# A change to a kernel

A Trainium2 kernel in Tile. Each change is traced through the code before it is run; then its result is given, and at the end why.

## The inputs

From the reference program:

~~~python
D_MODEL = 1024
BATCH = 1
SEQ = 256
DEPTH = 2
HEAD_DIM = 64
ROT_DIM = HEAD_DIM // 4
ROPE_THETA = 500000.0
BLOCK_Q = 128
NORM_EPS = 1e-6
N_EVEN = (DEPTH + 1) // 2
N_ODD = DEPTH // 2
A_HEADS = 8
A_KV_HEADS = 2
IDX_HEADS = 8
IDX_DIM = 32
IDX_ROT = IDX_DIM // 4
TOPK_MAX = 256
B_HEADS = 8
DILATED_PATTERNS = ((128, 1), (512, 4), (2048, 16))
EVEN_SPLITS = (A_HEADS * HEAD_DIM, A_KV_HEADS * HEAD_DIM, A_KV_HEADS * HEAD_DIM,
               IDX_HEADS * IDX_DIM, IDX_DIM, IDX_HEADS,
               B_HEADS * HEAD_DIM, B_HEADS * HEAD_DIM, B_HEADS * HEAD_DIM)
EVEN_IN = sum(EVEN_SPLITS)
EVEN_MIX = (A_HEADS + B_HEADS) * HEAD_DIM
C_HEADS = 8
C_NOPE = 64
C_ROPE = 32
C_V = 64
Q_LORA = 256
KV_LORA = 128
D_RNN = 512
RG_BLOCKS = 8
RG_BW = D_RNN // RG_BLOCKS
CONV_W = 4
RG_C = 8.0
ODD_SPLITS = (Q_LORA, KV_LORA, C_ROPE, D_RNN, D_RNN)
ODD_IN = sum(ODD_SPLITS)
ODD_MIX = C_HEADS * C_V + D_RNN
D_FF = 3584
N_EXPERTS = 8
TOP_K = 2
D_FF_EXPERT = 3584
~~~

The reference program's inputs, by name, type and shape:

~~~text
x: float32 [1, 256, 1024]
ev_norm_mix: float32 [1, 1024]
ev_w_in: float32 [1, 1024, 2600]
ev_w_out: float32 [1, 1024, 1024]
ev_norm_ffn: float32 [1, 1024]
ffn_w_gate: float32 [1, 1024, 3584]
ffn_w_up: float32 [1, 1024, 3584]
ffn_w_down: float32 [1, 3584, 1024]
od_norm_mix: float32 [1, 1024]
od_w_in: float32 [1, 1024, 1440]
mla_q_norm: float32 [1, 256]
mla_w_uq: float32 [1, 256, 768]
mla_kv_norm: float32 [1, 128]
mla_w_ukv: float32 [1, 128, 1024]
rg_conv_w: float32 [1, 4, 512]
rg_conv_b: float32 [1, 512]
rg_w_a: float32 [1, 8, 64, 64]
rg_b_a: float32 [1, 512]
rg_w_x: float32 [1, 8, 64, 64]
rg_b_x: float32 [1, 512]
rg_lambda: float32 [1, 512]
od_w_out: float32 [1, 1024, 1024]
od_norm_ffn: float32 [1, 1024]
moe_router: float32 [1, 1024, 8]
moe_w_gate: float32 [1, 8, 1024, 3584]
moe_w_up: float32 [1, 8, 1024, 3584]
moe_w_down: float32 [1, 8, 3584, 1024]
final_norm: float32 [1024]
~~~

## The kernel

This version passes the check below. Parts that the changes do not touch are left out, as marked.

~~~python
from contextlib import ExitStack
import numpy as np
import concourse.bass as bass
import concourse.tile as tile
from concourse import mybir
F32 = mybir.dt.float32
F32R = mybir.dt.float32r
BF16 = mybir.dt.bfloat16
I32 = mybir.dt.int32
AF = mybir.ActivationFunctionType
ALU = mybir.AluOpType
AXX = mybir.AxisListType.X
PSUM = bass.MemoryType.PSUM
P = 128
S = 256
NT = 2
D = 1024
KD = 8
FF = 3584
NC = 7
NE = 8
CAP = 128
EPS = 1e-6
NEG = -1e30
PICKED = -3e38
TOPK = 64
AHEAD = 3
# ... lines 28 to 34 stand in the diff
CE = {}
_o = 0
for _n, _w in (("ccA", 32), ("ssA", 32), ("ccI", 16), ("ssI", 16), ("cnt", 384), ("cb", 256)):
    CE[_n] = (_o, _o + _w)
    _o += _w
CE_W = _o
CB = {}
_o = 0
for _n, _w in (("idb", 128), ("tri", 128), ("mB", 256), ("low", 128), ("ones", 128)):
# ... lines 44 to 49 stand in the diff
               ("cbias", 4), ("ba", 4), ("bx", 4), ("lam", 4), ("rt", 64)):
    SV[_n] = (_o, _o + _w)
    _o += _w
SV_W = _o
def trunk(tc, I, out):
    nc = tc.nc
    ctx = ExitStack()
# ... lines 57 to 66 stand in the diff
        nc.sync.dma_start(cf, I["cf"])
        sv = glob.tile([P, SV_W], F32, name="sv")
        nc.sync.dma_start(xs[:, :, 512:1024], I["x"][1])
        nc.sync.dma_start(sv, I["sv"])
        cb = glob.tile([P, CB_W], BF16, name="cb")
        def c_f(n):
            return cf[:, CF[n][0]:CF[n][1]]
        def c_b(n):
            return cb[:, CB[n][0]:CB[n][1]]
        def c_s(n):
            return sv[:, SV[n][0]:SV[n][1]]
        idn = c_f("idn")
        sq = glob.tile([P, 512], BF16, name="sq")
        ones = glob.tile([P, P], F32, name="ones")
# ... lines 81 to 83 left out
        def pstile(w=512):
            return ps.tile([P, 512], F32, name="pst", tag="pst")[:, :w]
        def load(src, w, parts=1):
            t = rawp.tile([P, 4096], F32, name="raw", tag="raw")
            n = w // parts
            for i in range(0, w, n):
                nc.sync.dma_start(t[:, i:i + n], src[:, i:i + n])
            return t
        def behind(ins, prev):
            tc.add_manual_dep(ins.ins, prev.ins.name,
                              mybir.DependencyInfo(mybir.DependencyClass.NoSync, mybir.DependencyReason.DATA),
                              reason="order")
            return ins
        def carve(*shapes):
            t = rawp.tile([P, 4096], F32, name="raw", tag="raw")
            o, r = 0, []
            for sh in shapes:
                n = int(np.prod(sh))
                a = t[:, o:o + n]
                o += n
                names = "abcd"[:len(sh)]
                if len(sh) > 1:
                    a = a.rearrange(f"p ({' '.join(names)}) -> p {' '.join(names)}",
# ... lines 107 to 146 stand in the diff
                r = self.ready.pop(0)
                assert r[0].shape[-1] == w
                return r
        ws = Stream()
        for n, w in (("w_idx", 592), ("w_qa", 1024), ("w_kva", 1024), ("w_qb", 1024), ("w_kb", 1024), ("w_vb", 1024)):
            ws.chunk(I[n], [w] * (2 if n == "w_kva" else 4), 4 if n in ("w_idx", "w_qa") else 1)
        for n in range(2):
            ws.chunk(I["w_eo"][n], [1024] * 4)
        for c in range(NC + 1):
            if c < NC:
                ws.chunk(I["f_gu"][2 * c], [1024] * 4)
                ws.chunk(I["f_gu"][2 * c + 1], [1024] * 4)
            if c > 0:
                ws.chunk(I["f_d"][c - 1], [1024] * 4)
        ws.chunk(I["w_c"], [832] * 4)
        ws.chunk(I["w_xr"], [1024] * 4)
        ws.chunk(I["w_uqkv"], [768, 768, 1024])
# ... lines 164 to 175 stand in the diff
            for o, a, b, st, sp in group:
                ins.append(nc.tensor.matmul(o, a[0], b[0], start=st, stop=False))
                ins.append(nc.tensor.matmul(o, a[w], b[1 - w], start=False, stop=False))
            for o, a, b, st, sp in group:
                ins.append(nc.tensor.matmul(o, a[1 - w], b[w], start=False, stop=sp))
            if prev is not None:
                for i in ins:
                    behind(i, prev)
            return ins[-1]
# ... lines 185 to 204 left out
        def trans_split(src, ks, gain, H, L):
            for k0 in range(ks.start, ks.stop, 2):
                n = min(2, ks.stop - k0)
                pt = pstile().rearrange("p (k t) -> p k t", k=2)
                for k in range(n):
                    for tt in range(NT):
                        last = nc.tensor.transpose(pt[:, k, tt * P:(tt + 1) * P], src(k0 + k, tt), idn)
# ... lines 212 to 223 left out
        class Norm:
            def __init__(self, gain, pool=None, fp=None):
                self.gain, self.fp = gain, fp
                self.ss = tiny.tile([P, 2, NT], F32, name="ss", tag="ss")
                if fp is None:
                    self.H = pool.tile([P, KD, S], F32R, name="hTH", tag="hTH")
                    self.L = pool.tile([P, KD, S], F32R, name="hTL", tag="hTL")
            def half(self, n, squares=True):
                ks = range(4 * n, 4 * n + 4)
                def src(k, tt):
                    return xs[:, tt, k * P:(k + 1) * P]
                if self.fp is None:
                    last = trans_split(src, ks, self.gain, self.H, self.L)
                else:
                    for k in range(ks.start, ks.stop, 2):
                        pt = pstile().rearrange("p (k t) -> p k t", k=2)
                        for i in range(2):
                            for tt in range(NT):
                                last = nc.tensor.transpose(pt[:, i, tt * P:(tt + 1) * P], src(k + i, tt), idn)
# ... lines 243 to 249 left out
            def squares(self, n, prev=None):
                for tt in range(NT):
                    i = sumsq(xs[:, tt, n * 512:(n + 1) * 512], sq, self.ss[:, n, tt:tt + 1])
                    if prev is not None:
                        behind(i, prev)
# ... lines 255 to 316 left out
            def __init__(self, b, qT, kT, masks, va, cnt, o, pool, pairs=False):
                self.b, self.ns, self.w = b, b + 1, (b + 1) * P
                self.qT, self.kT, self.masks, self.va, self.cnt = qT, kT, masks, va, cnt
                self.o, self.pool, self.pairs = o, pool, pairs
            def scores(self):
                w = self.w
                sc = pb.tile([P, 2, 512], F32, name="pbt", tag="pbt")
# ... lines 324 to 333 left out
            def turn(self):
                self.pT = self.pool.tile([P, 2, 4, P], F32, name="pT", tag="pT")
                for st in range(self.ns):
                    tp = pstile().rearrange("p (h q) -> p h q", h=4)
                    for h in range(4):
                        nc.tensor.transpose(tp[:, h, :], self.e[:, h, st * P:(st + 1) * P], idn)
                    if self.cnt is None:
                        self.copy = nc.scalar.activation(self.pT[:, st], tp, AF.Copy)
                    else:
                        j = self.b + st
                        m = self.cnt[:, None, j * P:(j + 1) * P].to_broadcast([P, 4, P])
                        nc.vector.tensor_tensor(self.pT[:, st], tp, m, op=ALU.mult)
# ... lines 346 to 351 left out
                rc = tiny.tile([P, 4], F32, name="rc", tag="rc")
# ... lines 353 to 358 left out
        def attend(units, after, before={}):
# ... lines 360 to 371 left out
        def transposes(dst, blocks, rows=P):
# ... lines 373 to 379 left out
        hp = hs_.enter_context(tc.tile_pool(name="hp", bufs=1, reuse_waits="tile"))
        with ExitStack() as ph:
            ev = ph.enter_context(tc.tile_pool(name="ev", bufs=1, reuse_waits="tile"))
            ew = ph.enter_context(tc.tile_pool(name="ew", bufs=2, reuse_waits="tile"))
# ... lines 384 to 422 left out
                acc = ew.tile([P, S], F32, name="acc", tag="acc")
# ... lines 424 to 527 left out
        with ExitStack() as ph:
            ff = ph.enter_context(tc.tile_pool(name="ff", bufs=1, reuse_waits="tile"))
            fw = ph.enter_context(tc.tile_pool(name="fw", bufs=2, reuse_waits="tile"))
            hH, hL, rm = norm.H, norm.L, norm.rstd()
            rb = None
            y = []
            for n in range(2):
                y.append(pb.tile([P, NT, 512], F32, name=f"y{n}", tag="pbt"))
            def ff_down(c, aH, aL):
                for f in range(4):
                    wH, wL = ws.next(1024)
                    group = []
# ... lines 540 to 547 left out
            for c in range(NC):
                aH = fw.tile([P, 4, S], F32R, name="aH", tag="aH")
                aL = fw.tile([P, 4, S], F32R, name="aL", tag="aL")
                for f in range(4):
                    gu = pstile().rearrange("p (a t) -> p a t", a=2)
# ... lines 553 to 568 left out
            _, aH, aL = pend
            turned = None
            for n in range(2):
                m = slice(n * 512, (n + 1) * 512)
                for f in range(0, 4, 2):
                    wH, wL = ws.next(1024)
# ... lines 575 to 577 left out
                    for g in groups if f else [groups[0] + groups[1]]:
                        mm3(g, 1, turned)
                    if n == 1 and f == 0:
                        turned = norm.half(0)
                for tt in range(NT):
                    nc.vector.tensor_tensor(xs[:, tt, m], xs[:, tt, m], y[n][:, tt, :], op=ALU.add)
            norm.half(1)
# ... lines 585 to 590 stand in the diff
            cq, qf, kf = carve((NT, 416), (NT, 8, 96), (NT, 8, 96))
            gr, xr, cn, bdo = carve((4, S), (4, 3 + S), (NT, 384), (1024,))
            bd = bdo.rearrange("p (a j c) -> p a j c", a=2, j=4)
            nc.gpsimd.dma_start(bd, I["bd"])
            nc.gpsimd.memset(xr[:, :, 0:3], 0.0)
            hH, hL, rm = norm.H, norm.L, norm.rstd()
            def proj_ch(dst, hfs):
# ... lines 598 to 670 left out
            def gates():
                for g, dst in ((0, tr), (1, ti)):
                    for j2 in range(2):
                        pt = pstile().rearrange("p (a t) -> p a t", a=2)
                        for a in range(2):
                            j = j2 * 2 + a
                            nc.tensor.matmul(pt[:, a, :], bd[:, g, j, :], xc[:, j, :], start=True, stop=True)
                            nc.scalar.activation(dst[:, j, :], pt[:, a, :], AF.Tanh, scale=0.5,
                                                 bias=hb[:, g * 4 + j:g * 4 + j + 1])
                for j in range(4):
                    nc.scalar.activation(th[:, j, :], tr[:, j, :], AF.Tanh, scale=sp4[:, j:j + 1], bias=sp4[:, j:j + 1])
                for j in range(4):
                    nc.scalar.activation(av[:, j, :], tr[:, j, :], AF.Exp, scale=sm4[:, j:j + 1], bias=sm4[:, j:j + 1])
# ... lines 684 to 715 left out
            hnH = mo.tile([P, NT, D], F32R, name="hnH", tag="hnH")
            hnL = mo.tile([P, NT, D], F32R, name="hnL")
# ... lines 718 to 736 left out
            for a in (1, 0):
                for n in range(2):
                    for k0 in range(4 * a, 4 * a + 4, 2):
                        turned = None
                        if a == 0 and n == 1 and k0 == 2:
                            lps = pb.tile([P, 2, 512], F32, name="lps", tag="pbt")
                            turned = norm.half(0)
                        wH, wL = ws.next(1024)
                        group = []
# ... lines 746 to 751 left out
                        for g in ([group] if k0 != 2 or n == 0 else [group[0::NT], group[1::NT]]):
                            mm3(g, 1, turned)
                    if a == 0:
                        for tt in range(NT):
                            d = xs[:, tt, n * 512:(n + 1) * 512]
                            nc.vector.tensor_tensor(d, d, pts[n][tt], op=ALU.add)
            norm.half(1)
# ... lines 759 to 766 stand in the diff
            gate = mo.tile([P, NT, NE], F32, name="gate")
            den = mo.tile([P, NT], F32, name="den")
            two = mo.tile([P, NT, 8], F32, name="two")
            nc.vector.memset(two, 3.0e38)
            lg = mo.tile([P, NT, NE], F32, name="lg")
            nc.vector.tensor_copy(lg, lps[:, :, 0:NE])
            for tt in range(NT):
                nc.vector.max(top[:, tt, :], lg[:, tt, :])
            nc.vector.tensor_copy(two[:, :, 0:2], top[:, :, 0:2])
            for tt in range(NT):
# ... lines 777 to 796 stand in the diff
                nc.vector.scalar_tensor_tensor(nm, top[:, :, 0], -1.0, rm, op0=ALU.mult, op1=ALU.mult)
                for tt in range(NT):
                    r, b = rm[:, tt:tt + 1], nm[:, tt:tt + 1]
                    nc.scalar.activation(gate[:, tt, :], lg[:, tt, :], AF.Exp, bias=b, scale=r)
                    nc.scalar.activation(den[:, tt:tt + 1], top[:, tt, 1:2], AF.Exp, bias=b, scale=r)
                nc.vector.tensor_scalar(den, den, 1.0, None, op0=ALU.add)
# ... lines 803 to 898 stand in the diff
                for tt in range(NT):
                    sumsq(xs[:, tt, n * 512:(n + 1) * 512], sq, fss[:, tt, n:n + 1])
            def last_rstd():
# ... lines 902 to 965 stand in the diff
            cnt = nc.values_load(mci[0:1, 0:1], min_val=0, max_val=S)
            with tc.If(cnt > CAP):
                with tc.tile_pool(name="dr", bufs=1, space=bass.MemoryType.DRAM) as dr:
                    rd = dr.tile([NE, P, NT, 2], F32, name="rd")
                    for e in range(NE):
                        nc.sync.dma_start(rd[e], route[:, :, :, e])
                    with tc.For_i(0, NE, 1) as e:
# ... lines 973 to 997 stand in the diff
                    nc.vector.scalar_tensor_tensor(of[:, tt, c], xs[:, tt, c], fr[:, tt:tt + 1], gf[:, c],
                                                   op0=ALU.mult, op1=ALU.mult)
                    nc.sync.dma_start(out[0, tt * P:(tt + 1) * P, c], of[:, tt, c])
def _rope_table(rot):
    half = rot // 2
    inv = (1.0 / (np.float32(500000.0) ** (np.arange(half, dtype=np.float32) * np.float32(2.0 / rot)))).astype(np.float32)
    ang = (np.arange(S, dtype=np.float32)[:, None] * inv[None, :]).astype(np.float32)
# ... lines 1005 to 1008 left out
def _consts():
    import ml_dtypes
    cf = np.zeros((P, CF_W), np.float32)
    ce = np.zeros((P, CE_W), np.float32)
    cb = np.zeros((P, CB_W), np.float32)
    def put(n, v):
        if n in CF:
            cf[:, CF[n][0]:CF[n][1]] = v
        else:
            ce[:, CE[n][0]:CE[n][1]] = v
# ... lines 1019 to 1025 stand in the diff
        put("ss" + n, ss)
    d = np.arange(S)[:, None] - np.arange(S)[None, :]
    cnt = ((d >= 0) & (d <= 128)) * 1 + ((d >= 0) & (d <= 512) & (d % 4 == 0)) + ((d >= 0) & (d % 16 == 0))
    put("cnt", np.concatenate([cnt[0:P, 0:P].T, cnt[P:, 0:P].T, cnt[P:, P:].T], 1))
    tri = np.where(d[:P, :P] < 0, NEG, 0.0)
    put("cb", np.concatenate([np.zeros((P, P)), tri], 1))
    putb("idb", np.eye(P))
    putb("tri", tri)
# ... lines 1034 to 1040 stand in the diff
        k, n = w.shape
        return np.ascontiguousarray(w.reshape(k // P, P, n).transpose(1, 0, 2).reshape(P, -1))
    def ch(w):
        n = w.shape[1]
        return np.ascontiguousarray(
            w.reshape(KD, P, n // 512, 4, P).transpose(2, 1, 3, 0, 4).reshape(n // 512, P, 4096))
    def halves(w):
        return w.reshape(P, 4, 2, 512).transpose(0, 2, 1, 3).reshape(P, 4096)
    def col(v):
# ... lines 1050 to 1056 stand in the diff
    A["w_idx"] = kt(np.concatenate([qi, ki, wi], 1))
    A["w_qa"] = kt(qa.reshape(D, 8, 64)[:, perm].reshape(D, 512))
    A["w_kva"] = kt(np.concatenate([ka, va], 1))
    A["w_qb"], A["w_kb"], A["w_vb"] = kt(qb), kt(kb), kt(vb)
    wo = g["ev_w_out"][0]
    wo = np.concatenate([wo[:512].reshape(8, 64, D)[perm].reshape(512, D), wo[512:]], 0)
    A["w_eo"] = np.stack([kt(wo[:, :512]), kt(wo[:, 512:])])
    gu = np.stack([ch(g["ffn_w_gate"][0]), ch(g["ffn_w_up"][0])], 1).reshape(NC, 2, P, 2, 2, 1024)
# ... lines 1065 to 1093 left out
        A[n] = np.ascontiguousarray(
            g[k][0].reshape(NE, KD, P, NC, 512).transpose(0, 3, 2, 1, 4).reshape(NE, NC, P, 4096))
# ... lines 1096 to 1099 left out
def kernel(**inputs):
    import concourse.bacc as bacc
    from concourse.bass_utils import run_bass_kernel_spmd
    A = _layout(inputs)
    nc = bacc.Bacc("TRN2", target_bir_lowering=False, num_devices=1)
    I = {}
    arrays = {}
    for n, a in A.items():
        arrays["in_" + n] = np.ascontiguousarray(a)
        I[n] = nc.dram_tensor("in_" + n, a.shape, mybir.dt.from_np(a.dtype), kind="ExternalInput").ap()
# ... lines 1110 to 1114 left out
~~~

## The check

Each version is built for the chip and then run in the instruction-level simulator with its race detector on. The run must end, and the outputs must be finite and agree with the reference within bounds. A version can fail by a data race, a semaphore race, a deadlock, NaN or inf, wrong values, a read of memory that it has not written, or a refusal by the build. The simulator fills memory that was never written with NaN and refuses most reads of bytes that still belong to an earlier tile. Tile gives a tile its slot at its first write; tiles of one tag take their slots in the order in which the code first writes them, while other ready work may be reordered; a deadlock over slots is found when the kernel is built.

## Change 1, to the kernel above

~~~diff
--- before.py
+++ after.py
@@ -28,7 +28,7 @@
 DEBUG = {}
 CF = {}
 _o = 0
-for _n, _w in (("idn", 128), ("iota", 128), ("ccM", 64), ("ssM", 64)):
+for _n, _w in (("idn", 128), ("ccM", 64), ("ssM", 64)):
     CF[_n] = (_o, _o + _w)
     _o += _w
 CF_W = _o
@@ -44,6 +44,12 @@
     CB[_n] = (_o, _o + _w)
     _o += _w
 CB_W = _o
+CM = {}
+_o = 0
+for _n, _w in (("iota", 128), ("dG", 128), ("dS", 128), ("fold", 128)):
+    CM[_n] = (_o, _o + _w)
+    _o += _w
+CM_W = _o
 SV = {}
 _o = 0
 for _n, _w in (("g_em", 8), ("g_ef", 8), ("g_om", 8), ("g_of", 8), ("g_q", 2), ("g_kv", 1), ("cw", 16),
@@ -57,10 +63,11 @@
     with ctx:
         glob = ctx.enter_context(tc.tile_pool(name="glob", bufs=1))
         tiny = ctx.enter_context(tc.tile_pool(name="tiny", bufs=2))
-        rawp = ctx.enter_context(tc.tile_pool(name="rawp", bufs=6))
-        wp = ctx.enter_context(tc.tile_pool(name="wp", bufs=4))
         pb = ctx.enter_context(tc.tile_pool(name="pb", bufs=2, space=PSUM))
-        ps = ctx.enter_context(tc.tile_pool(name="ps", bufs=4, space=PSUM))
+        pre = ExitStack()
+        rawp = pre.enter_context(tc.tile_pool(name="rawp", bufs=6))
+        wp = pre.enter_context(tc.tile_pool(name="wp", bufs=4))
+        ps = pre.enter_context(tc.tile_pool(name="ps", bufs=4, space=PSUM))
         xs = glob.tile([P, NT, D], F32, name="xs")
         cf = glob.tile([P, CF_W], F32, name="cf")
         nc.sync.dma_start(xs[:, :, 0:512], I["x"][0])
@@ -107,40 +114,26 @@
                                     **{names[i]: sh[i] for i in range(1, len(sh))})
                 r.append(a)
             return r
-        def split(src, w, after=None):
+        def split(src, w):
             h = wp.tile([P, 1024], F32R, name="wH", tag="wH")
             l = wp.tile([P, 1024], F32R, name="wL", tag="wL")
-            i = (nc.scalar.activation(h[:, :w], src, AF.Copy),
-                 nc.vector.tensor_tensor(l[:, :w], src, h[:, :w].bitcast(F32), op=ALU.subtract))
-            if after is not None:
-                for a, b in zip(i, after):
-                    behind(a, b)
+            nc.scalar.activation(h[:, :w], src, AF.Copy)
+            nc.vector.tensor_tensor(l[:, :w], src, h[:, :w].bitcast(F32), op=ALU.subtract)
             return h[:, :w], l[:, :w]
-        class Direct:
-            def chunk(self, src, widths):
-                self.raw, self.at = load(src, sum(widths)), 0
-            def next(self, w):
-                self.at += w
-                return split(self.raw[:, self.at - w:self.at], w)
         class Stream:
             def __init__(self):
                 self.plan, self.ready, self.made = [], [], 0
-                self.spare = None
-            def chunk(self, src, widths, parts=1, spare=False, after=None):
+            def chunk(self, src, widths, parts=1):
                 o = 0
                 for w in widths:
-                    self.plan.append((src if o == 0 else None, sum(widths), o, w, parts, spare, after if o > 0 else None))
+                    self.plan.append((src if o == 0 else None, sum(widths), o, w, parts))
                     o += w
             def fill(self):
                 while len(self.ready) <= AHEAD and self.made < len(self.plan):
-                    src, total, o, n, parts, spare, after = self.plan[self.made]
+                    src, total, o, n, parts = self.plan[self.made]
                     if src is not None:
-                        self.raw = self.spare(src) if spare else load(src, total, parts)
-                    if spare:
-                        piece = self.raw[o // 2048][:, o % 2048:o % 2048 + n]
-                    else:
-                        piece = self.raw[:, o:o + n]
-                    self.ready.append(split(piece, n, after))
+                        self.raw = load(src, total, parts)
+                    self.ready.append(split(self.raw[:, o:o + n], n))
                     self.made += 1
             def next(self, w):
                 self.fill()
@@ -164,12 +157,6 @@
         ws.chunk(I["w_gr"], [1024] * 4)
         for n in range(2):
             ws.chunk(I["w_oo"][n], [1024] * 4)
-        for j in range(NE * NC):
-            q = 2 if j == NE * NC - 1 else 1
-            ws.chunk(I["m_g"][j // NC, j % NC], [1024] * 4)
-            ws.chunk(I["m_u"][j // NC, j % NC], [1024] * 4, q, spare=j == 2)
-            if j > 0:
-                ws.chunk(I["m_d"][(j - 1) // NC, (j - 1) % NC], [1024] * 4, q)
         later = tc.keep_in_program_order
         def mm3(group, w, prev=None):
             ins = []
@@ -585,6 +572,8 @@
             if "ff" in DEBUG:
                 nc.sync.dma_start(DEBUG["ff"].rearrange("t p d -> p t d"), xs)
         mo = ctx.enter_context(tc.tile_pool(name="mo", bufs=1, side="right", reuse_waits="tile"))
+        cm = mo.tile([P, CM_W], F32, name="cm")
+        nc.gpsimd.dma_start(cm, I["cm"])
         with ExitStack() as ph:
             od = ph.enter_context(tc.tile_pool(name="od", bufs=1, reuse_waits="tile"))
             ow = ph.enter_context(tc.tile_pool(name="ow", bufs=2, reuse_waits="tile"))
@@ -759,8 +748,47 @@
             if "od" in DEBUG:
                 nc.sync.dma_start(DEBUG["od"].rearrange("t p d -> p t d"), xs)
         hs_.close()
+        pre.close()
         with ExitStack() as ph:
-            mw = ph.enter_context(tc.tile_pool(name="mw", bufs=2, reuse_waits="tile"))
+            mraw = ph.enter_context(tc.tile_pool(name="mraw", bufs=8, reuse_waits="tile"))
+            wide = ph.enter_context(tc.tile_pool(name="wide", bufs=3, reuse_waits="tile"))
+            mw = ph.enter_context(tc.tile_pool(name="mw", bufs=1, reuse_waits="tile"))
+            pa = ph.enter_context(tc.tile_pool(name="pa", bufs=2, space=PSUM, reuse_waits="tile"))
+            def bank(tag="A", w=512):
+                return pa.tile([P, 512], F32, name=f"b{tag}", tag=tag)[:, :w]
+            class Pieces:
+                def __init__(self, plan):
+                    self.plan, self.ready, self.made = plan, [], 0
+                def fill(self, n=3):
+                    while len(self.ready) < n and self.made < len(self.plan):
+                        src, w, parts = self.plan[self.made]
+                        self.made += 1
+                        raw = mraw.tile([P, 2048], F32, name="mraw", tag="mraw")
+                        q = w // parts
+                        for i in range(0, w, q):
+                            nc.sync.dma_start(raw[:, i:i + q], src[:, i:i + q])
+                        h = wide.tile([P, 2048], F32R, name="wH", tag="wH")
+                        l = wide.tile([P, 2048], F32R, name="wL", tag="wL")
+                        nc.scalar.activation(h[:, :w], raw[:, :w], AF.Copy)
+                        nc.vector.tensor_tensor(l[:, :w], raw[:, :w], h[:, :w].bitcast(F32), op=ALU.subtract)
+                        self.ready.append((h[:, :w], l[:, :w]))
+                def take(self, n):
+                    self.fill(n)
+                    r, self.ready = self.ready[:n], self.ready[n:]
+                    return r
+            def chunk(src):
+                return [(src[:, 0:2048], 2048, 1), (src[:, 2048:4096], 2048, 1)]
+            steps = [(p + i, c) for p in range(0, NE, 2) for c in range(NC) for i in range(2)]
+            plan = []
+            for s in range(len(steps) + 1):
+                if s < len(steps):
+                    plan += chunk(I["m_g"][steps[s]])
+                if s >= 2:
+                    plan += chunk(I["m_d"][steps[s - 2]])
+                if s < len(steps):
+                    plan += chunk(I["m_u"][steps[s]])
+            plan += [(I["m_dl"][:, i:i + 1024], 1024, 1) for i in range(0, 4096, 1024)]
+            ws = Pieces(plan)
             top = mo.tile([P, NT, 8], F32, name="top")
             wk = mo.tile([P, NT, NE], F32, name="wk")
             sel = mo.tile([P, NT, NE], BF16, name="sel")
@@ -777,20 +805,24 @@
                 nc.vector.match_replace(out=wk[:, tt, :], in_to_replace=two[:, tt, :], in_values=lg[:, tt, :],
                                         imm_value=PICKED)
             nc.vector.tensor_tensor(sel, wk, lg, op=ALU.not_equal)
+            pt = bank(w=NE)
+            for tt in range(NT):
+                nc.tensor.matmul(pt, c_b("ones"), sel[:, tt, :], start=tt == 0, stop=tt == 1)
+            few = mo.tile([P, NE], F32, name="few")
+            nc.vector.tensor_scalar(few, pt, float(CAP // 2), None, op0=ALU.is_le)
+            fewi = mo.tile([P, NE], I32, name="fewi")
+            nc.vector.tensor_copy(fewi, few)
+            mc = mo.tile([P, 1], F32, name="mc")
+            nc.vector.tensor_reduce(mc, pt, axis=AXX, op=ALU.max)
+            mci = mo.tile([P, 1], I32, name="mci")
+            nc.vector.tensor_copy(mci, mc)
             posp = mo.tile([P, NT, NE], F32, name="posp")
             for tt in range(NT):
-                pt = pstile(NE)
+                pt = bank("T", NE)
                 nc.tensor.matmul(pt, c_b("low"), sel[:, tt, :], start=True, stop=tt == 0)
                 if tt == 1:
                     nc.tensor.matmul(pt, c_b("ones"), sel[:, 0, :], start=False, stop=True)
                 nc.vector.scalar_tensor_tensor(posp[:, tt, :], pt, 1.0, sel[:, tt, :], op0=ALU.add, op1=ALU.mult)
-            pt = pstile(NE)
-            for tt in range(NT):
-                nc.tensor.matmul(pt, c_b("ones"), sel[:, tt, :], start=tt == 0, stop=tt == 1)
-            mc = mo.tile([P, 1], F32, name="mc")
-            nc.vector.tensor_reduce(mc, pt, axis=AXX, op=ALU.max)
-            mci = mo.tile([P, 1], I32, name="mci")
-            nc.vector.tensor_copy(mci, mc)
             nm = mo.tile([P, NT], F32, name="nm")
             rm = norm.rstd()
             def gates():
@@ -803,96 +835,138 @@
                 nc.vector.reciprocal(den, den)
                 nc.vector.tensor_tensor(gate, gate, sel, op=ALU.mult)
                 nc.vector.tensor_tensor(gate, gate, den[:, :, None].to_broadcast([P, NT, NE]), op=ALU.mult)
-            def onehot(pos, n=2):
-                Se = mw.tile([P, NT, 2, P], F32R, name="Se", tag="Se")
-                for tt in range(NT):
-                    for i in range(n):
-                        nc.vector.tensor_scalar(Se[:, tt, i, :], c_f("iota"), pos[:, tt, i:i + 1], None, op0=ALU.is_equal)
-                return Se[:, :, 0:n, :]
-            def gather(out_, Se, n=2, first=False):
-                xH = mw.tile([P, KD, 2, P], F32R, name="xH", tag="xH")
-                xL = mw.tile([P, KD, 2, P], F32R, name="xL", tag="xL")
-                ST = mw.tile([P, 2, NT, P], F32R, name="ST", tag="ST")
+            def c_m(n):
+                return cm[:, CM[n][0]:CM[n][1]]
+            def onehots(pos, n, e=None):
+                Sg = mw.tile([P, NT, 2, P], F32R, name="Sg", tag="Sg")
+                Ss = mw.tile([P, NT, 2, P], F32R, name="Ss", tag="Ss")
+                io = mw.tile([P, 2, P], F32, name="io", tag="io")
+                for i in range(n):
+                    for a, (d, S_) in enumerate((("dG", Sg), ("dS", Ss))):
+                        at = c_m("iota")
+                        if e is not None:
+                            at = io[:, a, :]
+                            nc.vector.scalar_tensor_tensor(at, c_m(d), few[:, e + i:e + i + 1], c_m("iota"),
+                                                           op0=ALU.mult, op1=ALU.add)
+                        for tt in range(NT):
+                            nc.vector.tensor_scalar(S_[:, tt, i, :], at, pos[:, tt, i:i + 1], None, op0=ALU.is_equal)
+                return Sg[:, :, 0:n, :], Ss[:, :, 0:n, :]
+            def gather(out_, Sg, Ss, n=2, first=False):
+                X = mw.tile([P, KD, 2, 2, P], F32R, name="X", tag="X", bufs=2)
+                ST = mw.tile([P, 2, NT, P], F32R, name="ST", tag="ST", bufs=2)
                 rs = tiny.tile([P, 2], F32, name="rs", tag="rc")
-                out_.extend((xH[:, :, i, :], xL[:, :, i, :], ST[:, i], rs[:, i:i + 1]) for i in range(n))
-                for src, dst in ((hnH, xH), (hnL, xL)):
+                out_.extend((X[:, :, i], ST[:, i], rs[:, i:i + 1]) for i in range(n))
+                for h, src in enumerate((hnH, hnL)):
                     for k0 in range(0, KD, 2):
-                        pt = pstile().rearrange("p (k i j) -> p k i j", k=2, i=2)[:, :, 0:n, :]
+                        pt = bank("T" if first and k0 % 4 else "A").rearrange("p (k i j) -> p k i j", k=2, i=2)[:, :, 0:n, :]
                         for k in range(2):
                             c = slice((k0 + k) * P, (k0 + k + 1) * P)
                             for tt in range(NT):
-                                nc.tensor.matmul(pt[:, k], src[:, tt, c], Se[:, tt], start=tt == 0, stop=tt == 1)
-                        if first and dst is xL:
-                            nc.vector.tensor_copy(dst[:, k0:k0 + 2, 0:n, :], pt)
+                                nc.tensor.matmul(pt[:, k], src[:, tt, c], Sg[:, tt], start=tt == 0, stop=tt == 1)
+                        yield
+                        if first and h:
+                            nc.vector.tensor_copy(X[:, k0:k0 + 2, 0:n, h, :], pt)
                         else:
-                            nc.scalar.activation(dst[:, k0:k0 + 2, 0:n, :], pt, AF.Copy)
+                            nc.scalar.activation(X[:, k0:k0 + 2, 0:n, h, :], pt, AF.Copy)
                         yield
-                pt = pstile().rearrange("p (i a t) -> p i a t", i=2, a=2)
+                pt = bank().rearrange("p (i a t) -> p i a t", i=2, a=2)
                 for i in range(n):
                     for tt in range(NT):
-                        nc.tensor.transpose(pt[:, i, tt, :], Se[:, tt, i, :].bitcast(F32), idn)
+                        nc.tensor.transpose(pt[:, i, tt, :], Ss[:, tt, i, :].bitcast(F32), idn)
+                yield
                 nc.scalar.activation(ST[:, 0:n], pt[:, 0:n], AF.Copy)
-                pt = pstile(2)
+                yield
+                pt = bank(w=2)
                 for i in range(n):
                     for tt in range(NT):
-                        nc.tensor.matmul(pt[:, i:i + 1], Se[:, tt, i, :].bitcast(F32), rm[:, tt:tt + 1],
+                        nc.tensor.matmul(pt[:, i:i + 1], Ss[:, tt, i, :].bitcast(F32), rm[:, tt:tt + 1],
                                          start=tt == 0, stop=tt == 1)
+                yield
                 nc.vector.tensor_copy(rs[:, 0:n], pt[:, 0:n])
                 yield
-            def ffn_in(ws, xH, xL, rs, between=None):
-                gu = []
-                for i in range(2):
-                    if gu and between is not None:
-                        between()
-                    pt = pstile()
-                    for k0 in range(0, KD, 2):
-                        wH, wL = ws.next(1024)
-                        mm3([(pt, (xH[:, k0 + i, :], xL[:, k0 + i, :]),
-                              (wH[:, i * 512:(i + 1) * 512], wL[:, i * 512:(i + 1) * 512]),
-                              k0 + i == 0, k0 + i == KD - 1) for i in range(2)], 1)
-                    gu.append(pt)
-                h = mw.tile([P, 512], F32, name="h", tag="h")
-                nc.scalar.activation(h, gu[0], AF.Silu, scale=rs)
-                nc.vector.scalar_tensor_tensor(h, gu[1], rs, h, op0=ALU.mult, op1=ALU.mult)
-                return h
-            def flip(h, tags=("aH", "aL")):
-                tp = pstile().rearrange("p (f j) -> p f j", f=4)
-                for f in range(4):
-                    i = nc.tensor.transpose(tp[:, f, :], h[:, f * P:(f + 1) * P], idn)
-                aH = mw.tile([P, 4, P], F32R, name="aH", tag=tags[0], bufs=1 if tags[0] == "aH" else 2)
-                aL = mw.tile([P, 4, P], F32R, name="aL", tag=tags[1], bufs=1 if tags[1] == "aL" else 2)
-                i = (i, nc.scalar.activation(aH, tp, AF.Copy),
-                     nc.vector.tensor_tensor(aL, tp, aH.bitcast(F32), op=ALU.subtract))
-                return aH, aL, i
-            def ffn_out(ws, aH, aL, _, y, first, last, prev=None):
-                for f in range(4):
-                    wH, wL = ws.next(1024)
-                    mm3([(y[n], (aH[:, f, :], aL[:, f, :]),
-                          (wH[:, n * 512:(n + 1) * 512], wL[:, n * 512:(n + 1) * 512]),
-                          first and f == 0, last and f == 3) for n in range(2)], 1, prev if f > 1 else None)
-            def acc(apart=False):
-                if apart:
-                    return [pb.tile([P, 2, 512], F32, name="y", tag="pbt")[:, 0, :] for _ in range(2)]
+            def both(x):
+                return x.rearrange("p h j -> p (h j)")[:, 0:2 * P:2]
+            def products(group, few_):
+                for o, x, b, st, sp in group:
+                    if few_:
+                        nc.tensor.matmul(o, both(x), b[0], start=st, stop=False)
+                    else:
+                        nc.tensor.matmul(o, x[:, 0], b[0], start=st, stop=False)
+                        nc.tensor.matmul(o, x[:, 1], b[0], start=False, stop=False)
+                for o, x, b, st, sp in group:
+                    nc.tensor.matmul(o, both(x) if few_ else x[:, 0], b[1], start=False, stop=sp)
+            def arms(reg, fn):
+                if reg is None:
+                    fn(False)
+                else:
+                    for k in tc.Switch({mybir.EngineType.PE: reg}, 2):
+                        fn(k == 1)
+            def part(w, i):
+                return tuple(x[:, i * 512:(i + 1) * 512] for x in w)
+            def ffn_in(reg, ws, X):
+                pt = bank()
+                ps_ = ws.take(2)
+                def fn(few_):
+                    for j, w in enumerate(ps_):
+                        products([(pt, X[:, 4 * j + k], part(w, k), j + k == 0, j == 1 and k == 3) for k in range(4)], few_)
+                arms(reg, fn)
+                ws.fill()
+                return pt
+            def scaled(pt, rs, tag):
+                r = mw.tile([P, 512], F32, name=tag, tag=tag)
+                nc.scalar.activation(r, pt, AF.Copy, scale=rs)
+                return r
+            def turn(reg, gu):
+                tps = [bank("T").rearrange("p (f j) -> p f j", f=4) for _ in gu]
+                def fn(few_):
+                    for tp, x in zip(tps, gu):
+                        for f in range(4):
+                            c = slice(f * P, (f + 1) * P)
+                            if few_:
+                                nc.tensor.matmul(tp[:, f, :], x[:, c], c_m("fold"), start=True, stop=True)
+                            else:
+                                nc.tensor.transpose(tp[:, f, :], x[:, c], idn)
+                arms(reg, fn)
+                return tps
+            def activate(tps):
+                s = mw.tile([P, 4, P], F32, name="s", tag="s")
+                nc.scalar.activation(s, tps[0], AF.Silu)
+                nc.vector.tensor_tensor(s, s, tps[1], op=ALU.mult)
+                a = mw.tile([P, 4, 2, P], F32R, name="a", tag="a", bufs=2)
+                nc.scalar.activation(a[:, :, 0, :], s, AF.Copy)
+                nc.vector.tensor_tensor(a[:, :, 1, :], s, a[:, :, 0, :].bitcast(F32), op=ALU.subtract)
+                return a
+            def ffn_out(reg, ws, a, y, first, last):
+                ps_ = ws.take(2)
+                def fn(few_):
+                    for j, w in enumerate(ps_):
+                        products([(y[n], a[:, 2 * j + f], part(w, 2 * f + n), first and j + f == 0,
+                                   last and j + f == 2) for f in range(2) for n in range(2)], few_)
+                arms(reg, fn)
+            def acc():
                 y = pb.tile([P, 2, 512], F32, name="y", tag="pbt")
                 return [y[:, 0, :], y[:, 1, :]]
             def y_split(y, ns=(0, 1), yy=None):
                 if yy is None:
-                    yy = rawp.tile([P, 4, 1024], F32R, name="yy", tag="raw")
+                    yy = mraw.tile([P, 2, 1024], F32R, name="yy", tag="mraw")
                 yH, yL = (yy[:, i, :].rearrange("p (n c) -> p n c", n=2) for i in range(2))
                 for n in ns:
                     nc.scalar.activation(yH[:, n, :], y[n], AF.Copy)
                     nc.vector.tensor_tensor(yL[:, n, :], y[n], yH[:, n, :].bitcast(F32), op=ALU.subtract)
                 return yH, yL
-            def combine(yH, yL, gcol, ST, ns=(0, 1), prev=None):
+            def combine(yH, yL, gcol, ST, ns=(0, 1), tags="A"):
                 for n in ns:
                     for tt in range(NT):
-                        pt = pstile()
-                        i = nc.tensor.matmul(pt, ST[:, tt, :], yH[:, n, :], start=True, stop=False)
-                        if prev is not None:
-                            behind(i, prev)
+                        pt = bank(tags[(2 * n + tt) % len(tags)])
+                        nc.tensor.matmul(pt, ST[:, tt, :], yH[:, n, :], start=True, stop=False)
                         nc.tensor.matmul(pt, ST[:, tt, :], yL[:, n, :], start=False, stop=True)
+                        yield
                         d = xs[:, tt, n * 512:(n + 1) * 512]
                         nc.vector.scalar_tensor_tensor(d, pt, gcol[:, tt, :], d, op0=ALU.mult, op1=ALU.add)
+                        yield
+            def run(steps_):
+                for _ in steps_:
+                    pass
             fss = mo.tile([P, NT, 2], F32, name="fss")
             fr = mo.tile([P, NT], F32, name="fr")
             def squares(n):
@@ -902,64 +976,80 @@
                 t = tiny.tile([P, NT], F32, name="sst", tag="sst")
                 nc.vector.tensor_tensor(t, fss[:, :, 0], fss[:, :, 1], op=ALU.add)
                 nc.vector.tensor_copy(fr, rsqrt_mean(t, NT, D))
-            def spare(src):
-                r = [mw.tile([P, 2048], F32, name=f"w{t}", tag=t) for t in ("xH", "xL")]
-                for i in range(2):
-                    nc.sync.dma_start(r[i], src[:, i * 2048:(i + 1) * 2048])
-                return r
-            ws.spare = spare
-            cur = []
-            Se = onehot(posp[:, :, 0:2])
-            steps_ = gather(cur, Se, first=True)
-            for _ in range(KD):
-                next(steps_)
-            steps = [(e, c) for e in range(NE) for c in range(NC)]
-            done = prev = turned = None
-            for e, c in steps:
-                act = {}
-                def between():
-                    if done is not None:
-                        combine(*done)
-                    if prev is not None:
-                        act["a"] = flip(prev[0])
-                    next(steps_, None)
-                    next(steps_, None)
-                    if e == 0 and c == 1:
-                        gates()
-                if c == 0:
-                    xH, xL, ST, rs = cur.pop(0)
-                h = ffn_in(ws, xH, xL, rs, between)
-                if (e, c) == steps[-1]:
-                    gf = mw.tile([P, D], F32, name="gf", tag="xL")
-                    nc.gpsimd.dma_start(gf, I["g_f"].to_broadcast([P, D]))
-                    aH, aL, (turned, *after) = flip(h, ("xH", "xL"))
-                    ws.chunk(I["m_dl"], [1024] * 4, 4, after=after)
-                done = None
-                if prev is not None:
-                    _, pe_, pc, py, pST = prev
-                    ffn_out(ws, *act["a"], py, pc == 0, pc == NC - 1, turned)
-                    if pc == NC - 1:
-                        done = (*y_split(py), gate[:, :, pe_:pe_ + 1], pST)
-                if c == 0:
-                    y = acc(e == NE - 1)
-                if e + 1 < NE and e % 2 == 1 and c == 0:
-                    steps_ = gather(cur, onehot(posp[:, :, e + 1:e + 3]))
-                prev = (h, e, c, y, ST)
-            yy = None
-            for n in range(2):
-                for f in range(0, 4, 2):
-                    wH, wL = ws.next(1024)
-                    i = mm3([(y[n], (aH[:, f + i, :], aL[:, f + i, :]),
-                          (wH[:, i * 512:(i + 1) * 512], wL[:, i * 512:(i + 1) * 512]), False, f + i == 3)
-                         for i in range(2)], 1)
-                if n == 0:
-                    yy = rawp.tile([P, 4, 1024], F32R, name="yy", tag="raw")
-                    part = y_split(y, (0,), yy)
-            y_split(y, (1,), yy)
-            for n in range(2):
-                combine(*part, gate[:, :, NE - 1:NE], ST, (n,), i)
-                squares(n)
-            last_rstd()
+            regs = [nc.tensor.value_load(fewi[0:1, e:e + 1], min_val=0, max_val=1) for e in range(NE)]
+            gf = mw.tile([P, D], F32, name="gf", tag="gf")
+            nc.gpsimd.dma_start(gf, I["g_f"].to_broadcast([P, D]))
+            with tc.manual_schedule(engines={mybir.EngineType.PE, mybir.EngineType.DVE, mybir.EngineType.Activation}):
+                cur = []
+                ws.fill(1)
+                run(gather(cur, *onehots(posp[:, :, 0:2], 2, 0), first=True))
+                ws.fill()
+                jobs = []
+                def job():
+                    if not jobs:
+                        return None
+                    try:
+                        next(jobs[0])
+                        return jobs[0]
+                    except StopIteration:
+                        jobs.pop(0)
+                        return job()
+                y, kept, held = {}, {}, {}
+                n_steps = len(steps)
+                for s in range(n_steps + 1):
+                    if s < n_steps:
+                        e, c = steps[s]
+                        if c == 0:
+                            kept[e] = cur.pop(0)
+                        X, ST, rs = kept[e]
+                        pt = ffn_in(regs[e], ws, X)
+                        if s == 0:
+                            gates()
+                        g = scaled(pt, rs, "g")
+                    if s >= 1:
+                        tps = turn(regs[steps[s - 1][0]], held.pop(s - 1))
+                    j1 = job()
+                    if j1 is not None:
+                        next(j1)
+                    j2 = None
+                    if s >= 2:
+                        e2, c2 = steps[s - 2]
+                        if c2 == 0:
+                            y[e2] = acc()
+                        ffn_out(regs[e2], ws, held.pop(("a", s - 2)), y[e2], c2 == 0, c2 == NC - 1)
+                        if len(jobs) > 1:
+                            j2 = job()
+                        ws.fill()
+                    if s >= 1:
+                        held["a", s - 1] = activate(tps)
+                    if j2 is not None:
+                        next(j2)
+                    if s >= 2 and c2 == NC - 1:
+                        jobs.append(combine(*y_split(y[e2]), gate[:, :, e2:e2 + 1], kept[e2][1]))
+                    if s < n_steps:
+                        pt = ffn_in(regs[e], ws, X)
+                        held[s] = (g, scaled(pt, rs, "u"))
+                        if e % 2 == 1 and c == 0 and e + 1 < NE:
+                            jobs.append(gather(cur, *onehots(posp[:, :, e + 1:e + 3], 2, e + 1)))
+                for j in jobs:
+                    run(j)
+                a, yy = held.pop(("a", n_steps - 1)), None
+                e = NE - 1
+                for n in range(2):
+                    ps_ = ws.take(2)
+                    def fn(few_):
+                        for j, w in enumerate(ps_):
+                            products([(y[e][n], a[:, 2 * j + f], part(w, f), False, j + f == 2) for f in range(2)], few_)
+                    arms(regs[e], fn)
+                    ws.fill()
+                    if n == 0:
+                        yy = mraw.tile([P, 2, 1024], F32R, name="yy", tag="mraw")
+                        part_ = y_split(y[e], (0,), yy)
+                y_split(y[e], (1,), yy)
+                for n in range(2):
+                    run(combine(*part_, gate[:, :, e:e + 1], kept[e][1], (n,), "AT"))
+                    squares(n)
+                last_rstd()
             route = mo.tile([P, NT, 2, NE], F32, name="route")
             nc.vector.tensor_scalar(route[:, :, 0, :], posp, -float(CAP), None, op0=ALU.add)
             nc.vector.tensor_copy(route[:, :, 1, :], gate)
@@ -973,25 +1063,20 @@
                         re = tiny.tile([P, NT, 2], F32, name="re", tag="mx")
                         nc.sync.dma_start(re, rd[bass.ds(e, 1)].rearrange("a p t g -> (a p) t g"))
                         def w(n, c):
-                            return I[n][bass.ds(e, 1), c].rearrange("a p n -> (a p) n")
+                            return chunk(I[n][bass.ds(e, 1), c].rearrange("a p n -> (a p) n"))
                         got = []
-                        for _ in gather(got, onehot(re[:, :, 0:1], 1), 1):
-                            pass
-                        (xH, xL, ST, rs), = got
+                        run(gather(got, *onehots(re[:, :, 0:1], 1), 1))
+                        (X, ST, rs), = got
                         y = acc()
                         for c in range(NC):
-                            dw = Direct()
-                            def take():
-                                dw.chunk(w("m_u", c), [1024] * 4)
-                            dw.chunk(w("m_g", c), [1024] * 4)
-                            h = ffn_in(dw, xH, xL, rs, take)
-                            dw.chunk(w("m_d", c), [1024] * 4)
-                            ffn_out(dw, *flip(h), y, c == 0, c == NC - 1)
-                        combine(*y_split(y), re[:, :, 1:2], ST)
+                            dw = Pieces(w("m_g", c) + w("m_u", c) + w("m_d", c))
+                            gu = [scaled(ffn_in(None, dw, X), rs, t) for t in ("g", "u")]
+                            ffn_out(None, dw, activate(turn(None, gu)), y, c == 0, c == NC - 1)
+                        run(combine(*y_split(y), re[:, :, 1:2], ST))
                     for n in range(2):
                         squares(n)
                     last_rstd()
-            of, = carve((NT, D))
+            of = mraw.tile([P, NT, D], F32, name="of", tag="mraw")
             for tt in range(NT):
                 for n in range(2):
                     c = slice(n * 512, (n + 1) * 512)
@@ -1019,7 +1104,11 @@
     def putb(n, v):
         cb[:, CB[n][0]:CB[n][1]] = v
     put("idn", np.eye(P))
-    put("iota", np.arange(1, P + 1)[None, :])
+    cm = np.zeros((P, CM_W), np.float32)
+    j = np.arange(P)
+    for n, v in (("iota", j + 1), ("dG", j // 2 - j), ("dS", j % 64 - j)):
+        cm[:, CM[n][0]:CM[n][1]] = v[None, :]
+    cm[:, CM["fold"][0]:CM["fold"][1]] = (j % 64)[:, None] == (j // 2)[None, :]
     for n, rot in (("A", 16), ("I", 8), ("M", 32)):
         cc, ss = _rope_table(rot)
         put("cc" + n, cc)
@@ -1034,7 +1123,7 @@
     putb("mB", np.where(cnt[P:] > 0, 0.0, NEG))
     putb("low", (np.arange(P)[:, None] < np.arange(P)[None, :]))
     putb("ones", 1.0)
-    return cf, ce, cb.astype(ml_dtypes.bfloat16)
+    return cf, ce, cm, cb.astype(ml_dtypes.bfloat16)
 def _layout(inp):
     g = {k: np.asarray(v) for k, v in inp.items()}
     def kt(w):
@@ -1050,7 +1139,7 @@
         return v.reshape(-1, P).T
     A = {}
     A["x"] = g["x"].reshape(NT, P, 2, 512).transpose(2, 1, 0, 3)
-    A["cf"], A["ce"], A["cb"] = _consts()
+    A["cf"], A["ce"], A["cm"], A["cb"] = _consts()
     w = g["ev_w_in"][0]
     qa, ka, va, qi, ki, wi, qb, kb, vb = np.split(w, np.cumsum([512, 128, 128, 256, 32, 8, 512, 512]), axis=1)
     perm = [0, 4, 1, 5, 2, 6, 3, 7]
~~~

### Trace

1. The diff in order.
 - "iota" leaves `cf`; a new `CM` table holds "iota", "dG", "dS" and "fold", 512 fp32 columns.
 - `rawp`, `wp` and `ps` move into an `ExitStack` named `pre`.
 - `split` and `Stream` lose `after` and `spare`; `Direct` goes; the MoE chunks leave the plan.
 - `cm` is loaded into `mo`.
 - `pre.close()`, then pools `mraw` (8), `wide` (3), `mw`, `pa` (tags A and T, 2 each), and `Pieces`.
 - `few`, `fewi` and `mci` are computed earlier.
 - `onehots`, `gather` and `combine` become generators; `products`, `arms`, `turn`, `activate` are new.
 - The main loop runs in `manual_schedule`, with a `jobs` list pumped once or twice per step.
 - The overflow loop and `of` use the new helpers; host constants follow.

2. PSUM banks. `pb` has 2 slots of [P, 2, 512] fp32, 4 KiB each, so 4 banks. `pa` has tags A and T, 2 slots of one bank each, so 4 banks. The total is 8 of 8, and `ps` is closed before `pa` opens. Fits.

3. SBUF in the MoE phase. `mraw` 8 × 8192 = 65536. `wide` 2 × 3 × 8192 = 49152. `mw`: Sg 2048, Ss 2048, io 1024, X 2 × 16384, ST 2 × 2048, g, u and s 6144, a 2 × 4096, gf 4096, which sum to 60416. Total 175104 bytes. The removed set was `rawp` 98304, `wp` 32768 and old `mw` about 49152, which sum to 180224. The new phase is smaller even with 2 KiB for `cm`. The odd phase gains 1.5 KiB beside tiles whose lines are left out.

4. Does the packed path give right numbers? With `few` = 1, `at` = iota + dG = j//2 + 1, so `Sg` column j gathers position j//2 + 1, each token twice. `both(x)` flattens (h, j) to 256 columns and takes every second: 64 hi columns, then 64 lo columns. Output row r is hi of token r and row r + 64 is lo of it. `fold[p, j]` = (p % 64 == j // 2) sums the two rows and doubles the token again, so `a` has the same form. `Ss` uses j % 64 + 1, so `rs` matches each row, and `ST` adds y rows r and r + 64 into the token. With `few` = 0 both reduce to iota. The algebra closes. Unselected tokens have `posp` 0 and match nothing.

5. New operands. `value_load` reads `fewi`, written by `tensor_copy` before it. The stationary operand steps by 2 elements within a partition, and partitions stay in dim 0. PSUM reads come from ScalarE and VectorE only; GpSimd issues DMAs to SBUF. `cm` is loaded under its own name before `onehots`. These close.

6. Weight slots. `take(2)` leaves 1 ready of 3; the two taken are read inside `arms`, and `ws.fill()` follows. The two refills need the two slots just read. The order piece by piece is m_g, m_d (from s = 2), m_u, matching `ffn_in`, `ffn_out`, `ffn_in`. A `yy` stays in `mraw` over several steps; the other slots remain for raw pieces if slots come from the free pool. Two live `yy` still leave six.

7. Do jobs finish before their results are read? `gather` yields twice per tile: 8 tiles for X, 1 for ST, 1 for `rs`, so 10 tiles. `combine` has 4 tiles. Each step runs `j1 = job()` and `next(j1)`, one tile; a second tile runs only when `len(jobs) > 1` at that point in the step.

8. First gather job: appended at the end of s = 1 (e = 1, c = 0). Tiles run at s = 2 to 11. It is needed at s = 14, where `kept[e] = cur.pop(0)` for e = 2. Complete in time.

9. Second gather. Pair (0, 1) fills steps 0 to 13. At s = 14, s - 2 = 12 is e = 0, c = 6, so its combine c0 is appended after the pumps. At s = 15, j1 runs c0 tile 1; `jobs` holds one entry, so no j2. Then combine c1 is appended (s - 2 = 13), then the gather for experts 4 and 5 (e = 3, c = 0).
 - s = 16: c0 tiles 2, 3.
 - s = 17: c0 tile 4; the second `job()` meets StopIteration, pops, runs c1 tile 1.
 - s = 18: c1 tiles 2, 3.
 - s = 19: c1 tile 4; two entries are still listed, so j2 pops c1 and runs gather tile 1.
 - s = 20 to 27: `jobs` holds only the gather, one tile each, tiles 2 to 9.
 - s = 28: gather tile 10.

10. What is tile 10, and when is it wanted? Tiles 1 to 8 write X, tile 9 writes `ST`, tile 10 is `nc.vector.tensor_copy(rs[:, 0:n], pt[:, 0:n])`. Step 28 is p = 4, c = 0, i = 0, so e = 4. Its body begins `X, ST, rs = kept[e]`, `pt = ffn_in(...)`, `g = scaled(pt, rs, "g")`, and only later `j1 = job()`. `scaled` passes `scale=rs` to the ScalarE activation. That read is traced before the only write of this `rs` tile.

11. Can something close it? The pop succeeds, since `out_.extend` ran when the generator started at s = 19, so no Python error hides it. The read has no earlier writer for dependency tracking to order it behind, and the engines are kept in program order. `rs` is a fresh `tiny` tile of tag "rc" without a slot until its first write. No other line fills it. The count is 17 tiles due by s = 27 (3 + 4 + 10) against 12 steps plus 4 doubled ones, 16. One short.

12. Third gather, for experts 6 and 7: c0 is appended at s = 28; at s = 29 the finished gather is popped and c0 tile 1 runs, and the same pattern leaves its `rs` one step late at s = 42. X and ST are in time in both cases.

13. Forecast: the packed algebra, banks and weight order hold, while the `rs` read for expert 4 at step 28 comes before its write on every schedule, independent of data. The expected first failure is a read of a tile not yet written; the builder may itself be what reports it.

Verdict before the run: it reads memory that it has not written, or goes out of bounds (chance of passing: 8 in 100).

### Result

The version read memory that it had not written, or went out of bounds.

~~~text
RuntimeError: Attempt to read data for sbuf tensor rs_8797 (id: 1045) accessed memory that's potentially conflicting with
  - rs_4979 (line 857, 
~~~

## Trying a fix

Steps 9 to 11 found it: `rs_8797` fits the `rs` for expert 4, read with no write; `rs_4979`, whose entry is cut after line 857, likely held that `tiny` slot. `rs` must come by tile 9; `ST`, read only in `combine`, can be tile 10. This also mends step 42.

~~~diff
--- before.py
+++ after.py
@@ -870,11 +870,4 @@
                             nc.scalar.activation(X[:, k0:k0 + 2, 0:n, h, :], pt, AF.Copy)
                         yield
-                pt = bank().rearrange("p (i a t) -> p i a t", i=2, a=2)
-                for i in range(n):
-                    for tt in range(NT):
-                        nc.tensor.transpose(pt[:, i, tt, :], Ss[:, tt, i, :].bitcast(F32), idn)
-                yield
-                nc.scalar.activation(ST[:, 0:n], pt[:, 0:n], AF.Copy)
-                yield
                 pt = bank(w=2)
                 for i in range(n):
@@ -884,4 +877,11 @@
                 yield
                 nc.vector.tensor_copy(rs[:, 0:n], pt[:, 0:n])
+                yield
+                pt = bank().rearrange("p (i a t) -> p i a t", i=2, a=2)
+                for i in range(n):
+                    for tt in range(NT):
+                        nc.tensor.transpose(pt[:, i, tt, :], Ss[:, tt, i, :].bitcast(F32), idn)
+                yield
+                nc.scalar.activation(ST[:, 0:n], pt[:, 0:n], AF.Copy)
                 yield
             def both(x):
~~~

`rs` is now written at steps 27 and 41, ahead of its reads at 28 and 42. `ST` is written at 28 and 42, well before the combines appended at steps 42 and 56. Its two slots suffice: the combines of experts 0 and 1 end by step 19, those of 2 and 3 by step 33. `Ss` is rewritten only at 29. Counts and space stay the same. The remaining risk is a later fault that the stopped run hid, in the tail or the numbers. Chance of passing: 85 in 100.

The patched version passed the check.

The pass confirms that writing `rs` one tile earlier suffices in the simulator; the patched version was not run on a chip. The patch cures the fault, and the one order that it puts on `rs` is the one the read needs, behind its write. It gives up `ST`'s earlier place, harmless since `combine` comes later. The deadline stays tight: `rs` is written at step 27 for a read at 28. The cause's link of `rs_4979` to a slot in `tiny` stays a likelihood.

## Why change 1 failed

The rule that decides is that a read must follow its write; it comes from the message and the code's order. Before the change the gather did not queue behind combines: `between()` gave it two `next(steps_, None)` in each of the six steps from c = 1 to 6, twelve for nine pieces. A chip would be harmed: the code shows the first `g` of expert 4 scaled by stale bytes.

The trace in hindsight. The forecast was right. Step 9 decided it, with the tile count per step, and steps 10 and 11 tied it to `scaled` coming before `j1`. Recounted, 17 tiles against 16 stands, as do 175104 and 180224 bytes and the eight banks. One line of step 1 is false: `onehots` has no `yield` and returns its tiles, and `gather` was already a generator before the change, so only `combine` becomes one. The line on `few`, `fewi` and `mci` is also wrong in part: only `mci` is computed earlier, while `few` and `fewi` are new. The forecast rests on neither line.

Step 6 rests partly on a guess, "if slots come from the free pool"; the patched version leaves `mraw` and `wide` alone and builds and runs, which settles that doubt and the packed algebra of step 4 for the simulator, as far as the checked inputs take that path. Step 3 leaves the odd phase to left-out lines; it also fits.

The second lateness in step 12, for expert 6 at s = 42, follows from the same condition; in the patched version that `rs` is written at s = 41.

To carry over. When work is cut into generator steps pumped by a loop in program order, count the pumps granted between append and first use against the steps due, and check which write falls in the last step.
